# A change to a kernel

A Trainium2 kernel in Tile. Each change is traced through the code before it is run; then its result is given, and at the end why.

## The inputs

From the reference program:

~~~python
D_MODEL = 1024
BATCH = 1
SEQ = 512
DEPTH = 1
NSA_HEADS = 8
NSA_KV_GROUPS = 2
NSA_HEADS_PER_GROUP = NSA_HEADS // NSA_KV_GROUPS
NSA_HEAD_DIM = 64
CMP_BLOCK = 32
CMP_STRIDE = 16
CMP_RATIO = CMP_BLOCK // CMP_STRIDE
CMP_HIDDEN = 256
SLC_BLOCK = 64
SLC_TOPK = 16
WINDOW = 512
Q_BLOCK = 128
GLA_HEADS = 4
GLA_KEY_DIM = 64
GLA_VAL_DIM = 128
GLA_RANK = 16
GLA_TAU = 16.0
GLA_CHUNK = 64
MOE_GROUPS = 4
MOE_EXPERTS_PER_GROUP = 8
MOE_N_EXPERTS = MOE_GROUPS * MOE_EXPERTS_PER_GROUP
MOE_TOPK = 2
MOE_D_FF = 512
ROPE_THETA = 10000.0
EPS = 1e-6
NEG_INF = -1e30
FORCED_SCORE = 1e4
NSA_Q_W = NSA_HEADS * NSA_HEAD_DIM
NSA_KV_W = NSA_KV_GROUPS * NSA_HEAD_DIM
GLA_QK_W = GLA_HEADS * GLA_KEY_DIM
GLA_V_W = GLA_HEADS * GLA_VAL_DIM
IN_SPLITS = (NSA_Q_W,) + (NSA_KV_W,) * 6 + (3 * NSA_HEADS, GLA_QK_W, GLA_QK_W, GLA_V_W, GLA_RANK, GLA_V_W, D_MODEL, D_MODEL)
IN_WIDTH = sum(IN_SPLITS)
kernel_name = "hybrid_nsa_gla_hmoe_block"
~~~

The reference program's inputs, by name, type and shape:

~~~text
x: float32 [1, 512, 1024]
positions: int32 [1, 512]
g_mix: float32 [1, 1024]
w_in: float32 [1, 1024, 4904]
cmp_pos_k: float32 [1, 32, 64]
cmp_w1_k: float32 [1, 2048, 256]
cmp_b1_k: float32 [1, 256]
cmp_w2_k: float32 [1, 256, 64]
cmp_b2_k: float32 [1, 64]
cmp_pos_v: float32 [1, 32, 64]
cmp_w1_v: float32 [1, 2048, 256]
cmp_b1_v: float32 [1, 256]
cmp_w2_v: float32 [1, 256, 64]
cmp_b2_v: float32 [1, 64]
gla_w_a2: float32 [1, 16, 256]
gla_b_a: float32 [1, 256]
gla_norm_g: float32 [1, 512]
w_proj_nsa: float32 [1, 512, 1024]
w_proj_gla: float32 [1, 512, 1024]
w_out: float32 [1, 1024, 1024]
g_ffn: float32 [1, 1024]
w_grp: float32 [1, 1024, 4]
b_grp: float32 [1, 4]
w_exp: float32 [1, 1024, 32]
b_exp: float32 [1, 32]
w_gate: float32 [1, 32, 1024, 512]
w_up: float32 [1, 32, 1024, 512]
w_down: float32 [1, 32, 512, 1024]
g_final: float32 [1024]
~~~

## The kernel

This version passes the check below. Parts that the changes do not touch are left out, as marked.

~~~python
import itertools
import math
from contextlib import ExitStack
import numpy as np
import concourse.bass as bass
import concourse.bacc as bacc
import concourse.tile as tile
from concourse import mybir
from concourse.bass_utils import run_bass_kernel_spmd
F32 = mybir.dt.float32
F32R = mybir.dt.float32r
I32 = mybir.dt.int32
# ... lines 13 to 15 left out
OP = mybir.AluOpType
AX = mybir.AxisListType
PSUM = bass.MemoryType.PSUM
P = 128
T = 512
NT = 4
D = 1024
KD = 8
NE = 32
FF = 512
CAP = 64
EPS = 1e-6
ROOT = D ** -0.5
# ... lines 29 to 31 left out
AHEAD = 2
FILL0 = 5
FILL2 = 62
FIRST = ((0, 1), (1, 1), (2, 1), (3, 1), (4, 2), (6, 2))
WARM = 2
CMPT = (3, 1)
GLA = (3, "w0", "s0", "n0", "w1", 3, "e1", "s1", "n1", 6, "t0", "w2", 2, "e2", "s2", "n2", 5, "t1", "w3", 2, "e3",
       "n3", 5, "t2", 6, "t3")
NSA = (-1, -2, 10, -1, 5, -2, -3, -4, 3, -5, -6, 5, -3, 4, -4, 2, -5, 2, -6, 2, -7, -8, 14, -7, 1, -8, 1,
       -9, -10, 14, -9, 1, -10, 1, -11, -12, 7, -11, 2, -12)
def _w_in_columns():
    r = np.arange
    q = np.concatenate([r(h * 64, h * 64 + 64) for hh in range(4) for h in (hh, hh + 4)])
    chunks = [r(512, 768), r(1304, 1560), r(1560, 1816),
              np.concatenate([r(896, 1024), r(1152, 1280), r(1280, 1304), r(2328, 2344)]),
              r(1816, 2072), r(2072, 2328), r(2344, 2600), r(2600, 2856),
              q[:256], q[256:], np.concatenate([r(768, 896), r(1024, 1152)])]
    chunks += [r(3880 + 256 * i, 4136 + 256 * i) for i in range(4)]
    chunks += [r(2856 + 256 * i, 3112 + 256 * i) for i in range(4)]
# ... lines 51 to 57 stand in the diff
    "M": [("lt", 128), ("wr", 288), ("br", 36), ("i8", 8), ("gffT", 8), ("two", 36)],
}
PK, NPK = {}, {}
for _g, _l in _PACKS.items():
    _o = 0
    for _n, _w in _l:
        PK[_n] = (_g, _o, _w)
        _o += _w
    NPK[_g] = _o
PK_KEEP = PK["invf"][1]
def _levels():
    return [64, 32, 16, 8, 4, 2, 1]
def build(tc, A, dbg=None):
    nc = tc.nc
    dbg = dbg or {}
    top = ExitStack()
    mm = nc.tensor.matmul
    def pool(name, side, stack=None, **kw):
        return (stack or top).enter_context(tc.tile_pool(name=name, bufs=kw.pop("bufs", 1), side=side,
# ... lines 77 to 82 left out
    nc.sync.dma_start(keep, A["pkE"][:, :PK_KEEP])
    packs = {}
    def cst(n):
        g, o, w = PK[n]
        if g == "E":
            return keep[:, o:o + w] if o < PK_KEEP else packs[g][:, o - PK_KEEP:o - PK_KEEP + w]
        return packs[g][:, o:o + w]
    def load_pack(g, p, eng=None):
        o = PK_KEEP if g == "E" else 0
        packs[g] = p.tile([P, NPK[g] - o], F32, name="pk" + g)
        (eng or nc.sync).dma_start(packs[g], A["pk" + g][:, o:])
# ... lines 94 to 99 left out
    ident = cst("ident")
    E = mybir.EngineType
    Ust = ExitStack()
    upool = pool("upool", "left", Ust)
    r1 = pool("r1", "right")
    wst = pool("wst", "right")
# ... lines 106 to 111 left out
    uhi = upool.tile([P, KD, T], F32R, name="uhi")
    ulo = upool.tile([P, KD, T], F32R, name="ulo")
    def split(hi, lo, src, lo_engine=nc.vector, gain=None):
        if gain is None:
            nc.scalar.activation(hi, src, AF.Copy)
            lo_engine.tensor_tensor(lo, src, hi.bitcast(F32), op=OP.subtract)
        else:
            nc.scalar.activation(hi, src, AF.Copy, scale=gain)
            nc.vector.scalar_tensor_tensor(lo, src, gain, hi.bitcast(F32), op0=OP.mult, op1=OP.subtract)
    raws = [0]
    def wload(src, K, n, pieces=2, into=None, raws_in=None, gain=None):
        if into:
            hi, lo = (into[0].tile([P, K * n], F32R, name=nm) for nm in into[1:])
        else:
            hi, lo = (wst.tile([P, K * n], F32R, name=nm, bufs=2) for nm in ("whi", "wlo"))
        s = K * n // pieces
        for i in range(pieces):
            c = slice(i * s, (i + 1) * s)
            if raws_in:
                raw = raws_in.tile([P, s], F32, name=f"raw{i}")
            else:
                raw = wst.tile([P, s], F32, name=f"raw{raws[0] % 3}")
# ... lines 134 to 138 left out
    woff = np.cumsum([0] + [1024 * len(c) for c in CHUNKS]).tolist()
    def zload(c, **kw):
        n = len(CHUNKS[c])
        return wload(A["w_in"][woff[c]:woff[c + 1]].rearrange("(p m) -> p m", p=P), KD, n, **kw)
# ... lines 143 to 145 left out
    def z_tok_steps(w, evac, n=256, per=2, into=None):
        hi, lo = w
        for t0 in range(0, NT, per):
            ps = into[t0] if into and t0 in into else psz.tile([P, per, n], F32, name="z")
            for i in range(per):
                ts = slice((t0 + i) * P, (t0 + i + 1) * P)
                for k in range(KD):
                    mm(ps[:, i], uhi[:, k, ts], hi[:, k], start=k == 0, stop=False)
                    mm(ps[:, i], uhi[:, k, ts], lo[:, k], start=False, stop=False)
                    mm(ps[:, i], ulo[:, k, ts], hi[:, k], start=False, stop=k == KD - 1)
                    yield
            evac(t0, ps)
    def z_T_steps(w, half, evac):
        hi, lo = w
        cs = slice(half * P, half * P + P)
        ps = psz.tile([P, T], F32, name="z")
        for k in range(KD):
            mm(ps, hi[:, k, cs], uhi[:, k], start=k == 0, stop=False)
            mm(ps, lo[:, k, cs], uhi[:, k], start=False, stop=False)
            mm(ps, hi[:, k, cs], ulo[:, k], start=False, stop=k == KD - 1)
            yield
# ... lines 167 to 183 left out
    xTh = [r1.tile([P, 4, T], F32, name=f"s{i}") for i in range(2)]
# ... lines 185 to 190 left out
    nc.scalar.activation(warm, one, AF.Copy)
    c0 = [wst.tile([P, KD, 256], F32R, name=n, bufs=2) for n in ("whi", "wlo")]
    c0src = A["w_in"][:1024 * 256].rearrange("(p m) -> p m", p=P)
    sq = [ep.tile([P, T], F32, name=f"sq{i}") for i in range(4)]
    for k0, n in FIRST:
        ks = slice(k0, k0 + n)
        xk = xTh[k0 // 4][:, k0 % 4:k0 % 4 + n]
        nc.sync.dma_start(xk, A["xT"][:, ks])
        raw = ep.tile([P, n, 256], F32, name=f"c0raw{k0}")
        nc.sync.dma_start(raw, c0src[:, 256 * k0:256 * (k0 + n)])
        g = lambda k: cst("gmix")[:, k:k + 1]
        for k in range(k0, k0 + n):
            nc.scalar.activation(uhi[:, k], xk[:, k - k0], AF.Copy, scale=g(k))
        split(c0[0][:, ks], c0[1][:, ks], raw, nc.vector)
# ... lines 205 to 207 left out
    for i in range(4):
# ... lines 209 to 211 left out
        nc.scalar.activation(sq2, xk[:, 1], AF.Square)
# ... lines 213 to 215 left out
    nc.sync.dma_start(posi, A["pos"])
    load_pack("E", ep)
    zps = psS.tile([P, 2, T], F32, name="S")
    for k in range(KD):
        for half in range(2):
            cs = slice(half * P, half * P + P)
            mm(zps[:, half], c0[0][:, k, cs], uhi[:, k], start=k == 0, stop=False)
            mm(zps[:, half], c0[1][:, k, cs], uhi[:, k], start=False, stop=False)
            mm(zps[:, half], c0[0][:, k, cs], ulo[:, k], start=False, stop=k == KD - 1)
    with tc.high_priority(offset=HP):
        for i in range(1, 4):
            nc.vector.tensor_tensor(sq[0], sq[0], sq[i], op=OP.add)
        ssq = psT.tile([P, NT], F32, name="T")
        for tt in range(NT):
            mm(ssq[:, tt:tt + 1], sq[0][:, tt * P:tt * P + P], one, start=tt == 0, stop=tt == NT - 1, skip_group_check=True)
        ms = ep.tile([P, NT], F32, name="ms")
        nc.vector.tensor_scalar(ms, ssq, 1.0 / D, EPS, op0=OP.mult, op1=OP.add)
        nc.gpsimd.tensor_tensor(rstd, ms, nhalf, op=OP.pow)
    nc.vector.tensor_scalar(sh, rstd, 0.5, None, op0=OP.mult)
    for i, f in enumerate((4.0 / P, 4.0 * EPS)):
# ... lines 236 to 242 left out
    def evac_v(t0, ps):
        nc.scalar.activation(vsw[:, t0], ps[:, 0, :256], AF.Copy, scale=rstd[:, t0:t0 + 1])
        nc.vector.tensor_scalar(ga[:, t0], ps[:, 0, 256:296], rstd[:, t0:t0 + 1], None, op0=OP.mult)
    s3 = psS.tile([P, 2, T], F32, name="S")
    z_tok(w_c3, evac_v, n=296, per=1, into={i: s3[:, i:i + 1, :296] for i in range(2)})
    tp = psT.tile([P, NT, P], F32, name="T")
# ... lines 249 to 263 left out
    rest, parts = two_pi, []
# ... lines 265 to 278 left out
    cs_ = ep.tile([P, 5, 32], F32, name="cs")
# ... lines 280 to 295 left out
    def evac_gv(c0):
        def f(t0, ps):
            for i in range(2):
                nc.scalar.activation(gvv[:, t0 + i, c0:c0 + 256], ps[:, i], AF.Copy,
                                     scale=rstd[:, t0 + i:t0 + i + 1])
# ... lines 301 to 309 left out
    X = []
    for kv, half, pe in ((0, 1, "posv"), (1, 0, "posk")):
# ... lines 312 to 333 left out
        nc.scalar.activation(hx2, hx2, AF.Tanh, scale=math.sqrt(2.0 / math.pi))
        nc.vector.scalar_tensor_tensor(h1, hx2, 1.0, h1, op0=OP.add, op1=OP.mult)
        hT = ep.tile([P, 2, P], F32, name="hT")
        tp = psT.tile([P, NT, P], F32, name="T")
# ... lines 338 to 345 left out
        vp = psT.tile([P, 64], F32, name="T")
# ... lines 347 to 393 left out
        for half in range(2):
            z_T(w, half, ev)
    tp = psT.tile([P, NT, P], F32, name="T")
# ... lines 397 to 409 left out
    tp = psT.tile([P, NT, P], F32, name="T")
# ... lines 411 to 418 left out
        ps = aps[:, hp]
# ... lines 420 to 423 left out
    nc.scalar.activation(t1, t1, AF.Exp, scale=-1.0)
# ... lines 425 to 461 left out
        ps = psS.tile([P, 8, 2, 64], F32, name="S")
# ... lines 463 to 470 left out
    EK = r1.tile([P, 2, 2, T], F32, name="s3")
    Eb, kdT = EK[:, 0], EK[:, 1]
    ebl = gp.tile([P, 2, NT], F32, name="ebl")
    nc.scalar.activation(Eb, b_, AF.Exp, scale=S16)
# ... lines 475 to 480 left out
    nc.scalar.activation(kdT, kdT, AF.Exp, scale=-S16)
# ... lines 482 to 484 left out
        tp = psT.tile([P, NT, P], F32, name="T")
# ... lines 486 to 489 left out
    def evac_gr(c0):
        def f(t0, ps):
            for i in range(2):
                t = t0 + i
                ts = gp.tile([P, 256], F32, name="tr", bufs=2)
                g = Gs[:, t, c0:c0 + 256]
                nc.scalar.activation(ts, ps[:, i], AF.Tanh, scale=sh[:, t:t + 1])
                nc.vector.scalar_tensor_tensor(g, ts, 1.0, ps[:, i], op0=OP.add, op1=OP.mult)
# ... lines 498 to 507 left out
        for half in range(2):
# ... lines 509 to 531 left out
    def finish_q(dst):
        def f(t, a):
            sp = rp["p"].tile([P, 2, 4, 64], F32R, name="sp", bufs=2)
            a4 = a.rearrange("p (h g) d -> p h g d", g=2)
            nc.scalar.activation(sp[:, :, 0::3], a4, AF.Copy)
            nc.vector.tensor_tensor(sp[:, :, 1:3], a4, sp[:, :, 0::3].bitcast(F32), op=OP.subtract)
            yield
            tp = psT.tile([P, NT, P], F32, name="T")
            s8 = sp.bitcast(F32).rearrange("p h s d -> p (h s d)")
            for j in range(4):
                nc.tensor.transpose(tp[:, j], s8[:, j * P:j * P + P], ident)
            nc.scalar.activation(dst()[:, :, t * P:(t + 1) * P], tp, AF.Copy)
        return f
    def finish_k(t, a):
        ts = slice(t * P, t * P + P)
# ... lines 547 to 551 left out
        tp = psT.tile([P, NT, P], F32, name="T")
# ... lines 553 to 555 left out
        tp = psT.tile([P, NT, P], F32, name="T")
# ... lines 557 to 602 left out
        tp = psT.tile([P, NT, P], F32, name="T")
# ... lines 604 to 653 left out
        nc.vector.scalar_tensor_tensor(d, d, 1.0, ps, op0=OP.add, op1=OP.mult)
# ... lines 655 to 661 left out
        nc.vector.scalar_tensor_tensor(d, d, 1.0, ps, op0=OP.add, op1=OP.mult)
# ... lines 663 to 669 left out
    def compressed(tt):
# ... lines 671 to 675 left out
        p2 = wp.tile([P, 4, 2, 62], F32, name="pc")
# ... lines 677 to 680 left out
        wide = lambda t: t[:, :, :, None].to_broadcast([P, 4, 2, NCMP])
        msk = cst("cmpm")[:, tt * 62:tt * 62 + 62].rearrange("p (g n) -> p g n", g=2)
        nc.vector.tensor_tensor(pg, sc[:, :, :, 0], msk[:, None].to_broadcast([P, 4, 2, NCMP]), op=OP.add)
        nc.vector.tensor_tensor(pg, sc[:, :, :, 1], pg, op=OP.add)
        nc.vector.tensor_reduce(mn8, pg, axis=AX.X, op=OP.min)
        nc.vector.tensor_tensor(pg, pg, wide(mn8), op=OP.subtract)
        nc.scalar.activation(pc, pc, AF.Exp, scale=-1.0)
        nc.vector.tensor_reduce(w8, pg, axis=AX.X, op=OP.add)
# ... lines 689 to 692 left out
        if tt == 0:
            nc.vector.tensor_tensor(pc, pc, cst("ok0")[:, None, :].to_broadcast([P, 4, 62]), op=OP.mult)
        nc.scalar.activation(p2[:, :, 0].bitcast(F32R), pc, AF.Copy)
        nc.vector.tensor_tensor(pc.bitcast(F32R), pc, p2[:, :, 0], op=OP.subtract)
        yield
        tp = psT.tile([P, NT, P], F32, name="T")
        for hh in range(4):
            nc.tensor.transpose(tp[:124, hh], p2[:, hh].rearrange("p s n -> p (s n)"), ident)
        pcT = wp.tile([P, 4, P], F32R, name="pcT")
        nc.vector.tensor_copy(pcT[:124], tp[:124])
        yield
        po = po_of[tt] = psO.tile([P, 4, P], F32, name="o")
        for j, n in ((0, 124), (1, 62)):
            mm(po.rearrange("p h q -> p (h q)"), vcBD[j][:n].rearrange("p g d -> p (g d)"),
               pcT[:n].rearrange("p h q -> p (h q)"), start=j == 0, stop=False, skip_group_check=True)
        yield
# ... lines 709 to 711 left out
    def scores(us):
        todo = []
        for tt, br, hp, i, nh, grp in us:
            n = P * (tt + 1)
            sc = grp["sc", i] = psS.tile([P, nh, n], F32, name="S")
            todo += [(sc[:, j], q_(tt, hh, g), kA[:, br, g, :n], kB[:, br, :n], slice(g * 64, g * 64 + 64))
                     for j, (hh, g) in enumerate(heads_of(hp, i, nh))]
# ... lines 719 to 724 left out
    def softmax(tt, br, hp, i, nh, grp):
# ... lines 726 to 732 left out
        for j in range(nh):
            nc.vector.tensor_tensor_reduce(out=sc[:, j], in0=sc[:, j], in1=cst("cm")[:, T - n:], scale=1.0,
                                           scalar=3e38, op0=OP.add, op1=OP.min, accum_out=one_of(0, j))
            nc.scalar.activation(pr[:, j], sc[:, j], AF.Exp, scale=-1.0, bias=one_of(0, j), accum_out=one_of(1, j))
        st3 = grp["st3"]
        nc.vector.reciprocal(st3[:, 2, i:i + nh], st3[:, 1, i:i + nh])
        for j, (hh, g) in enumerate(heads):
# ... lines 740 to 743 left out
    def transposed(tt, i, nh, pr, grp):
# ... lines 745 to 747 left out
        tp = psT.tile([P, nh * kn, P], F32, name="T")
        for j in range(nh):
            for kt in range(kn):
                nc.tensor.transpose(tp[:, j * kn + kt], pr[:, j, kt * P:kt * P + P], ident)
        dst = grp["PT"].rearrange("p a b k q -> p (a b k) q")[:, i * kn:(i + nh) * kn]
        if i // nh % 2:
            nc.scalar.activation(dst, tp, AF.Copy)
        else:
            nc.vector.tensor_copy(dst, tp)
    def values(tt, br, hp, grp):
        for kt in range(tt + 1):
            for g in range(2):
                v0 = br * P + g * 64
                p = grp["PT"][:, g, :, kt] if tt < 2 else grp["PT"][:, :, g, kt]
                mm(po_of[tt][g * 64:g * 64 + 64, 2 * hp:2 * hp + 2], vsw[:, kt, v0:v0 + 64], p,
                   start=False, stop=br == 1 and kt == tt, skip_group_check=True)
    def attended(tt):
# ... lines 765 to 768 left out
        nc.scalar.activation(v(oN["hi"]), po_of[tt], AF.Copy)
        nc.vector.tensor_tensor(v(oN["lo"]), po_of[tt], v(oN["hi"]).bitcast(F32), op=OP.subtract)
    ahead_by(16 - FILL0 - (sum(f for f in NSA if f > 0) - 64), gate3)
    fillers = [(lambda i=i: wload(A["w_pg"][i], 4, 512, pieces=4, gain=lambda k: cst("gng")[:, k:k + 1]), lambda w, i=i: proj_steps(w, oThi, oTlo, evac_yb, i))
# ... lines 773 to 775 left out
    def steps():
        yield from gate3
        for i, (_, run) in enumerate(fillers):
            if i + 1 < len(fillers):
                w.append(fillers[i + 1][0]())
            yield from run(w[i])
# ... lines 782 to 793 left out
    first = [n for n, u in enumerate(units) if not n or units[n - 1][0] != u[0]]
    plan = [FILL0 + 32 * (n + 1) // first[1] for n in range(first[1])]
    rest = len(units) - first[1]
    plan += [FILL0 + 32 + (FILL2 * (n + 1)) // rest for n in range(rest)]
# ... lines 798 to 812 left out
    for n, (tt, br, hp, i, nh, grp) in enumerate(units):
# ... lines 814 to 825 left out
        if i + nh == 4:
# ... lines 827 to 832 left out
            later.append(fin)
# ... lines 834 to 841 left out
    for i in range(2):
        for _ in proj_steps(wload(A["w_pn"][i], 4, 512), oN["hi"], oN["lo"], evac_ya, i):
# ... lines 844 to 849 left out
    Ust.close()
    hpool = pool("hpool", "left")
    h4 = hpool.tile([P, NT, D], F32, name="h")
    h = [h4[:, t] for t in range(NT)]
    nc.sync.dma_start(h4, A["x"].rearrange("(t p) d -> p t d", p=P))
    W8 = hpool.tile([P, NT, NE // 2, 8], F32R, name="W8")
    val = hpool.tile([P, NT, NE], F32, name="val")
    rstd2 = hpool.tile([P, NT], F32, name="rstd2")
    cint = hpool.tile([P, 1], I32, name="cint")
    wk = pool("work", "right")
    RAst = ExitStack()
    ringA = pool("ring", "right", RAst)
    tiles = [(hpool, f"b{i}", 1, 2) for i in (0, 1)]
    tiles += [(ringA, f"a{i}", 1, 2) for i in (3, 4, 5, 6, 7, 9, 10)] + [(wst, "wlo", 2, 2)] * 2
    EARLY = len(tiles)
    tiles += [(ringA, f"a{i}", 1, 2) for i in range(3)]
    for i in (2, 4):
        tiles += [(wst, "whi", 2, 2)] + [(r1, f"s{j}", 1, 2) for j in (i, (i + 1) % 5)]
# ... lines 868 to 874 stand in the diff
                for e in (2 * p, 2 * p + 1):
                    v = A[n][e].rearrange("(p k) f -> p k f", p=P)
                    c = v.shape[1] // 2
                    yield v[:, c * k:c * k + c]
        for p in range(NE // 2):
            yield from rows_of("w_gate", p, range(p > 0, 2))
            yield from rows_of("w_up", p, range(2))
            if p < NE // 2 - 1:
                yield from rows_of("w_gate", p + 1, range(1))
                yield from rows_of("w_down", p, range(2))
        for c0, n in TAIL:
            for e in (NE - 2, NE - 1):
                yield A["w_down"][e].rearrange("(p k) f -> p k f", p=P)[:, :, c0:c0 + n]
    todo = list(pieces())
    ready, at, used, taken, free = {}, [0], [0], [0], [0]
    def load(i, t):
        k, n = todo[i].shape[1:]
        ready[i] = t[:, :k * n].rearrange("p (k f) -> p k f", k=k)
        nc.sync.dma_start(ready[i], todo[i])
    def fetch(count=1):
        for _ in range(count):
            if at[0] == len(todo):
                return
            if used[0] == len(ring) and tiles:
                p_, tag, b, n = tiles.pop(0)
                ring.append(p_.tile([P, n * 1024], F32, name=tag, bufs=b))
# ... lines 901 to 910 left out
    tokc = wk.tile([P, NT], F32, name="tokc")
    nc.gpsimd.iota(tokc, pattern=[[P, NT]], base=-T, channel_multiplier=1, allow_small_or_imprecise_dtypes=True)
    tokr = wk.tile([P, T], F32, name="tokr")
    nc.gpsimd.iota(tokr, pattern=[[1, T]], base=-T, channel_multiplier=0, allow_small_or_imprecise_dtypes=True)
    for i, f in ((3, 1.0), (7, 0.0)):
        nc.gpsimd.tensor_scalar(W8[:, :, :, i], tokc[:, :, None].to_broadcast([P, NT, NE // 2]), f, 1.0, op0=OP.mult, op1=OP.mult)
    dpool = pool("dram", None, bufs=1, space=bass.MemoryType.DRAM)
    hs = dpool.tile([T, D], F32, name="hs")
    ssq2 = wk.tile([P, NT, 5], F32, name="ssq2")
    nc.vector.memset(ssq2[:, :, 4:], EPS)
# ... lines 921 to 924 left out
    vhi = wk.tile([P, 8, P], F32R, name="xb")
    wrs = vhi[:, 4:].rearrange("p a b -> p (a b)")[:, :432].rearrange("p (k n) -> p k n", k=6)
    vhi = vhi[:, :4].rearrange("p (j t) c -> p j t c", j=2)
    vlo = wk.tile([P, 2, 2, P], F32R, name="hdT")
    vT2 = None
    def w_out_done(q, t, ps):
        cq = slice(q * 256, q * 256 + 256)
# ... lines 932 to 934 left out
        yield
        if q < 3 and t % 2:
            yield
        with tc.high_priority(offset=HP):
            tp = psT.tile([P, 2, P], F32, name="T")
            for j in range(2):
                nc.tensor.transpose(tp[:, j], d[:, j * P:j * P + P], ident)
            if q < 3:
                hi, lo = (v[:, :, t // 2] for v in (vhi, vlo))
                nc.scalar.activation(hi, tp, AF.Copy)
                nc.vector.tensor_tensor(lo, tp, hi.bitcast(F32), op=OP.subtract)
            else:
                vT = vT2[:, t // 2]
                if t < 2:
                    nc.scalar.activation(vT, tp, AF.Copy)
                else:
                    nc.vector.tensor_copy(vT, tp)
            jk = psS.tile([P, 256], F32, name="S")
            nc.scalar.activation(jk, d, AF.Square, scale=ROOT, accum_out=ssq2[:, t, q:q + 1])
        yield
        if q < 3:
            if t < 2:
                return
            yield
        for j in range(2):
            k = 2 * q + j
            if q < 3:
                o = lgT[:, t % 2 * 256:t % 2 * 256 + 256]
                mm(o, wrs[:, k], vhi[:, j].rearrange("p t c -> p (t c)"), start=k == 0 and t == 2, stop=False, skip_group_check=True)
                mm(o[:36], wrs[:, k, :36], vlo[:, j].rearrange("p t c -> p (t c)"), start=False, stop=k == 5,
                   skip_group_check=True)
            else:
                mm(lgs[t], vT[:, j], wr8[:, k], start=False, stop=k == KD - 1, skip_group_check=True)
    loads = ExitStack()
    loads.enter_context(tc.manual_schedule(engines={E.SP}))
    raw_out = []
    for q in range(4):
        w3 = A["w_out"][q].rearrange("p (k n) -> p k n", k=KD)
        if q == 0:
            raw_out.append([wst.tile([P, 4, 256], F32, name=f"raw{i}") for i in (0, 2)])
            for kh in range(2):
                nc.sync.dma_start(raw_out[0][kh], w3[:, 4 * kh:4 * kh + 4])
        else:
            raw = ringA.tile([P, KD, 256], F32, name=f"a{q - 1}")
            nc.sync.dma_start(raw, w3)
            raw_out.append([raw[:, :4], raw[:, 4:]])
    for i in range(EARLY):
        if i == 2:
            load_pack("M", wk)
        fetch()
    fetch(2)
    wr8 = cst("wr").rearrange("p (k n) -> p k n", k=KD)
    nc.vector.tensor_tensor(wr8, wr8, cst("gffT")[:, :, None].to_broadcast([P, KD, 36]), op=OP.mult)
    for k, o in enumerate((0, 36)):
        w = wrs[:, :, o:o + 36]
        if k == 0:
            nc.scalar.activation(w, wr8[:, :6], AF.Copy)
        else:
            nc.vector.tensor_tensor(w, wr8[:, :6], wrs[:, :, :36].bitcast(F32), op=OP.subtract)
    tmp, used_ = wk.tile([P, D], F32, name="xa"), [0]
    def temp(*shape):
# ... lines 996 to 999 left out
        return t.rearrange(f"p ({names}) -> p {names}", **dict(zip("abc", shape)))
    sm = temp(9, NT)
    row = lambda i: sm[:, i]
    wide = lambda a, n: a[:, :, None].to_broadcast([P, NT, n])
    tt, red = nc.vector.tensor_tensor, nc.vector.tensor_reduce
# ... lines 1005 to 1009 left out
    for q in range(4):
        with tc.manual_schedule(engines={E.PE} if q < 3 else {E.PE, E.Pool}) if True else ExitStack():
            ps2 = [psz.tile([P, 2, 256], F32, name="z") for _ in range(2)]
            for kh in range(2):
                w = wst.tile([P, 2, 4, 256], F32R, name="whi", bufs=2)
# ... lines 1015 to 1017 left out
                for t in (0, 2, 1, 3):
                    ts = slice(t * P, t * P + P)
                    ps = ps2[t // 2][:, t % 2]
                    for k in range(4):
                        mhi, mlo = (m[:, k, ts] for m in Mt[kh])
                        mm(ps, mhi, w[:, 0, k], start=t % 2 == 0 and kh == 0 and k == 0, stop=False, skip_group_check=True)
                        mm(ps, mhi, w[:, 1, k], start=False, stop=False, skip_group_check=True)
                        mm(ps, mlo, w[:, 0, k], start=False, stop=kh == 1 and k == 3, skip_group_check=True)
                    advance()
                    if q == 3 and kh and t == 0:
                        lgTs = tmp[:72, 512:]
                        nc.vector.tensor_copy(lgTs, lgT)
                        vT2 = wk.tile([P, 2, 2, P], F32, name="hdT")
                    if q == 3 and kh and t == 2:
                        for tt_ in range(NT):
                            c = tt_ % 2 * 256 + tt_ // 2 * P
                            mm(lgs[tt_], lgTs[:, c:c + P], cst("two")[:72], start=tt_ in (0, 3), stop=False, skip_group_check=True)
                    if kh:
                        finishing.append(w_out_done(q, t, ps))
# ... lines 1037 to 1039 left out
            if q == 3:
                with tc.high_priority(offset=HP):
                    for c in (slice(0, 3), slice(3, 4)):
                        red(row(0)[:, c], ssq2[:, c], axis=AX.X, op=OP.add)
                        nc.gpsimd.tensor_tensor(rstd2[:, c], row(0)[:, c], nhalf[:, c], op=OP.pow)
    ps = psS.tile([P, T], F32, name="S")
# ... lines 1046 to 1049 left out
    tmpr = wk.tile([P, 8, P], F32R, name="xb")
    ltr, onr = tmpr[:, 0], tmpr[:, 1]
    nc.gpsimd.tensor_copy(ltr, cst("lt"))
    nc.gpsimd.tensor_copy(onr, one.to_broadcast([P, P]))
    L = temp(NT, 36)
    for t in range(NT):
        nc.vector.scalar_tensor_tensor(L[:, t], lgs[t], rstd2[:, t:t + 1], cst("br"), op0=OP.mult, op1=OP.add)
    Lg = L[:, :, :4]
    iota = cst("i8")
    def first_max(x, n, m, s1, s2):
        red(m, x, axis=AX.X, op=OP.max)
        tt(s1, x, wide(m, n), op=OP.is_equal)
        nc.vector.scalar_tensor_tensor(s1, s1, -100.0, iota[:, None, :n].to_broadcast([P, NT, n]),
                                       op0=OP.mult, op1=OP.add)
        red(row(1), s1, axis=AX.X, op=OP.min)
# ... lines 1065 to 1069 left out
    red(row(3), g4[:, 2], axis=AX.X, op=OP.add)
    gsel = g4[:, 1][:, :, :, None].to_broadcast([P, NT, 4, 8])
# ... lines 1072 to 1074 left out
    red(e8[:, 0], big.rearrange("p t g e -> p t e g"), axis=AX.X, op=OP.add)
# ... lines 1076 to 1080 left out
    tt(e8[:, 2:4], iota[:, None, None].to_broadcast([P, 2, NT, 8]),
       at8[:, :, :2].rearrange("p t c -> p c t")[:, :, :, None].to_broadcast([P, 2, NT, 8]), op=OP.is_equal)
    tt(e8[:, 4], e8[:, 2], e8[:, 3], op=OP.add)
    Sel = tmpr[:, 2].rearrange("p (t g e) -> p t g e", t=NT, g=4)
    over = lambda a: a[:, :, None, :].to_broadcast([P, NT, 4, 8])
# ... lines 1086 to 1088 left out
    rk = psz.tile([P, NT + 1, NE], F32, name="z")
    rkf = rk.rearrange("p t e -> p (t e)")
    mm(rkf[:, :NT * NE], ltr, Sf, start=True, stop=False, skip_group_check=True)
    for t in range(1, NT + 1):
        mm(rkf[:, t * NE:], onr, Sf[:, :(NT + 1 - t) * NE], start=False, stop=t == NT, skip_group_check=True)
# ... lines 1094 to 1106 left out
    for i in range(2):
        for c in range(2):
            nc.gpsimd.tensor_tensor(W8[:, :, :, 4 * i + c].rearrange("p t (g e) -> p t g e", g=4),
                                    parts8[:, i, :, c::2].bitcast(F32)[:, :, None, :].to_broadcast([P, NT, 4, 4]),
                                    g4[:, 1][:, :, :, None].to_broadcast([P, NT, 4, 4]), op=OP.mult)
        nc.gpsimd.tensor_copy(W8[:, :, :, 4 * i + 2], wide(r2[:, i].bitcast(F32), NE // 2))
    slot = cst("slot")
    rows = (slice(0, 64), slice(64, 128))
# ... lines 1115 to 1117 left out
    def one_hot(quad):
        oh = wst.tile([P, NT, 4, CAP], F32R, name="raw2")
        for t in range(NT):
            tt(oh[:, t], slot[:, None, :].to_broadcast([P, 4, CAP]),
               val[:, t, 4 * quad:4 * quad + 4][:, :, None].to_broadcast([P, 4, CAP]), op=OP.is_equal)
        return oh
    with tc.high_priority(offset=HP), tc.manual_schedule(engines={E.DVE}):
        ranks(slice(0, 4))
        oh = one_hot(0)
        ranks(slice(4, NE))
    cmax = wk.tile([P, 1], F32, name="cmax")
    red(cmax, rk[:, NT], axis=AX.X, op=OP.max)
# ... lines 1130 to 1133 left out
    pp = pool("psM", None, PMst, space=PSUM)
# ... lines 1135 to 1138 left out
    def gather_rows(pair):
        nc.gpsimd.indirect_dma_start(out=rows_in, out_offset=None, in_=hs[:, :],
                                     in_offset=bass.IndirectOffsetOnAxis(ap=slots[pair][1][:, :1], axis=0),
                                     bounds_check=T - 1, oob_is_err=False)
    def turn_rows(pair):
        xs[pair] = wk.tile([P, KD, P], F32, name="x" + "ab"[pair % 2])
        tp = pp.tile([P, KD, P], F32, name="y")
        for k in range(KD):
            nc.tensor.transpose(tp[:, k], rows_in[:, k::KD], ident)
        return tp
    def turned(pair, tp):
        for ks in ((slice(0, 4), slice(4, 8)) if pair == 0 else (slice(0, 8),)):
            nc.vector.tensor_tensor(xs[pair][:, ks], tp[:, ks], cst("gff8")[:, ks, None].to_broadcast([P, ks.stop - ks.start, P]), op=OP.mult)
    def first_rows():
        for half in range(2):
            cs = slice(half * 512, half * 512 + 512)
            ps = pp.tile([P, 512], F32, name="cT"[half], bufs=2)
            for t in range(NT):
                mm(ps, fl2(oh[:, t, :2]).bitcast(F32), h[t][:, cs], start=t == 0, stop=t == NT - 1)
            if half == 0:
                nc.scalar.activation(rows_in[:, cs], ps, AF.Copy)
            else:
                nc.vector.tensor_copy(rows_in[:, 512:768], ps[:, :256])
                nc.scalar.activation(rows_in[:, 768:], ps[:, 256:], AF.Copy)
    def slots_of(pair):
        tp = pp.tile([P, 2, 4], F32, name="c", bufs=2)
        for t in range(NT):
            mm(tp.rearrange("p i c -> p (i c)"), fl2(oh[:, t, pair % 2 * 2:pair % 2 * 2 + 2]), W8[:, t, pair],
               start=t == 0, stop=t == NT - 1)
        cw = wk.tile([P, 6], F32, name="cw", bufs=4)
        s4 = cw[:, 2:]
        red(s4, tp.rearrange("p i c -> p c i"), axis=AX.X, op=OP.add)
        nc.vector.tensor_copy(cw[:, 1:2], s4[:, 2:3])
        for i in range(2):
            nc.vector.tensor_tensor(cw[rows[i], 0:1], s4[rows[i], i:i + 1], s4[rows[i], 2:3], op=OP.mult)
        idx = None
        if pair > 0:
            idx = wk.tile([P, 1], I32, name="idx", bufs=2)
            nc.vector.tensor_scalar(idx, s4[:, 3:4], float(T), None, op0=OP.add)
        slots[pair] = cw, idx
    def spread(pair):
        nc.vector.tensor_scalar(ohs.rearrange("p t s -> p (t s)"), tokr, slots[pair][0][:, 5:6], None, op0=OP.is_equal)
    def combine(yh, c0):
        cs = slice(c0, c0 + 512)
        for t in range(NT):
            ps = pp.tile([P, 512], F32, name="ccTT"[t], bufs=2)
            for i, y in enumerate(yh):
                mm(ps, ohs[:, t].bitcast(y.dtype), y, start=i == 0, stop=i == len(yh) - 1)
            tt(acc[t][:, cs], acc[t][:, cs], ps, op=OP.add)
    def scaled(y, cw, c0=0):
        hi, lo = (t[:, c0:c0 + y.shape[1]] for t in (yhi, ylo))
        nc.scalar.activation(hi, y, AF.Copy, scale=cw[:, 0:1])
        nc.vector.scalar_tensor_tensor(lo, y, cw[:, 0:1], hi.bitcast(F32), op0=OP.mult, op1=OP.subtract)
        return hi, lo
    oy = wst.tile([P, 2, 512], F32R, name="raw1")
    ohs, yhi = oy[:, 0].rearrange("p (t s) -> p t s", t=NT), oy[:, 1]
# ... lines 1195 to 1208 stand in the diff
            yield
            yield
            combine(pyh, 512)
            if not last:
                tp = turn_rows(pair + 1)
                spread(pair)
# ... lines 1215 to 1227 stand in the diff
            ps = ab[pair, tag]
            for k in ks:
                if k % 4 == 0:
                    halves[tag] = [weights() for _ in range(2)]
                w = halves[tag]
                for i in range(2):
                    mm(ps[rows[i]], xs[pair][:, k, i * CAP:i * CAP + CAP], w[i][:, k % 4], start=k == 0, stop=k == KD - 1)
# ... lines 1235 to 1240 stand in the diff
            first_rows()
            turned(0, turn_rows(0))
            slots_of(0)
            slots_of(1)
            gather_rows(1)
            for tag, k in [("g", k) for k in range(0, KD, 2)] + [("u", k) for k in range(0, KD, 2)]:
                up_proj(tag, (k, k + 1))
                if (tag, k) == ("u", 4):
                    turned(1, turn_rows(1))
            cw = slots[0][0]
            ylo = wk.tile([P, 512], F32R, name="hdT")
        else:
            cw = slots[pair][0]
            between = rest_of(*before)
            for tag, k in [("g", k) for k in range(4, KD, 2)] + [("u", k) for k in range(0, KD, 2)]:
                up_proj(tag, (k, k + 1))
                next(between, None)
        sl = wk.tile([P, FF], F32, name="pkM")
        nc.scalar.activation(sl, ab[pair, "g"], AF.Silu, scale=cw[:, 1:2])
        if not last:
            tt(sl, sl, ab[pair, "u"], op=OP.mult)
            up_proj("g", range(4), pair + 1)
# ... lines 1263 to 1266 left out
        if not last:
            tp = pp.tile([P, 4, P], F32, name="T", bufs=2)
            for j in range(4):
                nc.tensor.transpose(tp[:, j], sl[:, j::4], ident)
            hdT = sl.rearrange("p (j s) -> p j s", j=4)
            nc.vector.tensor_copy(hdT[:, :2], tp[:, :2])
            nc.scalar.activation(hdT[:, 2:], tp[:, 2:], AF.Copy)
            if 0 < pair < NE // 2 - 2:
                slots_of(pair + 2)
            if pair == 0:
                oh = one_hot(1)
            y = pp.tile([P, D], F32, name="y")
            for j in range(4):
                if j % 2 == 0:
                    w = [weights() for _ in range(2)]
                for half in range(2):
                    hs_ = slice(half * 512, half * 512 + 512)
# ... lines 1284 to 1286 left out
                    refill()
                if j == 1 and pair + 2 < NE // 2:
                    if pair == 0:
                        slots_of(2)
                    gather_rows(pair + 2)
                    if pair % 2 and pair + 3 < NE // 2:
                        oh = one_hot((pair + 3) // 2)
            if pair == 0:
                spread(0)
            order.close()
            before = (cw, y, scaled(y[:, :512], cw))
        else:
            hdT = wk.tile([P, 4, P], F32, name="xb")
            for j in range(4):
                tt(sl[:, j::4], sl[:, j::4], ab[pair, "u"][:, j::4], op=OP.mult)
                tp = pp.tile([P, P], F32, name="Tc"[j % 2], bufs=2)
                nc.tensor.transpose(tp, sl[:, j::4], ident)
                if j % 2:
# ... lines 1305 to 1398 stand in the diff
    Ost = ExitStack()
    op_ = pool("over", "left", Ost)
    oq = pool("psV", None, Ost, bufs=2, space=PSUM)
    nmax = nc.values_load(cint[0:1, 0:1], min_val=0, max_val=T)
    with tc.If(nmax > CAP):
        wov = op_.tile([P, NT, NE], F32, name="wov")
        w16 = lambda t: t.rearrange("p t (c i) -> p t c i", i=2)
        wf = W8.bitcast(F32)
        wsum = op_.tile([P, NT, NE], F32, name="wsum")
        nc.vector.tensor_tensor(w16(wsum), wf[:, :, :, :2], wf[:, :, :, 4:6], op=OP.add)
        nc.vector.scalar_tensor_tensor(wov, val, CAP - 1000.0, wsum, op0=OP.is_ge, op1=OP.mult)
        vT4 = [wst.tile([P, 4, T], F32, name=n, bufs=2) for n in ("whi", "wlo")]
        vf = r1.tile([P, KD, P], F32, name="s2")
        for t in range(NT):
            hx = wst.tile([P, D], F32, name="raw0")
            nc.sync.dma_start(hx, hs[t * P:(t + 1) * P, :])
            nc.vector.tensor_scalar(vf, hx.rearrange("p (a k) -> p k a", k=KD), rstd2[:, t:t + 1], None, op0=OP.mult)
            for k0 in (0, 4):
                tp = oq.tile([P, NT, P], F32, name="a")
                for k in range(4):
                    nc.tensor.transpose(tp[:, k], vf[:, k0 + k], ident)
                nc.vector.tensor_tensor(vT4[k0 // 4][:, :, t * P:t * P + P], tp,
                                        cst("gff8")[:, k0:k0 + 4, None].to_broadcast([P, 4, P]), op=OP.mult)
        with tc.For_i(0, NE) as e:
            W = {}
            for n, k in (("w_gate", KD), ("w_up", KD), ("w_down", 4)):
                W[n] = op_.tile([P, k, 4096 // k], F32, name=n)
                nc.sync.dma_start(W[n], A[n][bass.ds(e, 1)].rearrange("o (p k) f -> p (o k) f", p=P))
            wc = op_.tile([P, NT], F32, name="wc")
            nc.vector.tensor_copy(wc[:, :, None], wov[:, :, bass.ds(e, 1)])
            hd4 = r1.tile([P, 4, T], F32, name="s0")
            for j in range(4):
                a = oq.tile([P, T], F32, name="a")
                b = oq.tile([P, T], F32, name="b")
                for k in range(KD):
                    mm(a, W["w_gate"][:, k, j::4], vT4[k // 4][:, k % 4], start=k == 0, stop=k == KD - 1)
                for k in range(KD):
                    mm(b, W["w_up"][:, k, j::4], vT4[k // 4][:, k % 4], start=k == 0, stop=k == KD - 1)
                nc.scalar.activation(hd4[:, j], a, AF.Silu)
                nc.vector.tensor_tensor(hd4[:, j], hd4[:, j], b, op=OP.mult)
            for t in range(NT):
                for half in range(2):
                    hs = slice(half * 512, half * 512 + 512)
                    a = oq.tile([P, T], F32, name="a")
                    for j in range(4):
                        mm(a, hd4[:, j, t * P:t * P + P], W["w_down"][:, j, hs], start=j == 0, stop=j == 3)
# ... lines 1445 to 1453 stand in the diff
    top.close()
def pack(inputs):
    f = lambda n: np.ascontiguousarray(np.asarray(inputs[n]))
    x = f("x")[0]
    d = {"x": x, "xT": np.ascontiguousarray(x.T.reshape(KD, P, T).transpose(1, 0, 2))}
    w_in = f("w_in")[0]
    d["w_in"] = np.concatenate([np.ascontiguousarray(
        w_in[:, c].reshape(KD, P, len(c)).transpose(1, 0, 2)).reshape(-1) for c in CHUNKS])
    pos = f("positions")[0]
    pi = np.zeros((P, 5), pos.dtype)
    pi[:, :4] = pos.reshape(NT, P).T
# ... lines 1465 to 1470 stand in the diff
    d["w_pg"] = halves(f("w_proj_gla")[0].reshape(4, P, D).transpose(1, 0, 2))
    wo = f("w_out")[0].reshape(KD, P, 4, 256).transpose(2, 1, 0, 3)
    d["w_out"] = np.ascontiguousarray(wo).reshape(4, P, -1)
    for n in "kv":
        d["w1" + n] = np.ascontiguousarray(f("cmp_w1_" + n)[0].reshape(16, P, 256).transpose(1, 0, 2))
    pk = {g: np.zeros((P, n), np.float32) for g, n in NPK.items()}
    def put(n, a):
        g, o, w = PK[n]
        a = np.asarray(a)
        pk[g][:a.shape[0], o:o + w] = a.reshape(a.shape[0], w)
    put("gmix", f("g_mix")[0].reshape(KD, P).T)
    put("ba", f("gla_b_a")[0].reshape(2, P).T)
    for n in "kv":
        put("pos" + n, f("cmp_pos_" + n)[0].reshape(16, 2, 64).transpose(1, 2, 0).reshape(P, 16))
        put("b2" + n, np.repeat(f("cmp_b2_" + n), P, 0))
        put("w2" + n, f("cmp_w2_" + n)[0].reshape(2, P, 64).transpose(1, 0, 2))
    put("b1", np.repeat(np.stack([f("cmp_b1_v")[0], f("cmp_b1_k")[0]]), 64, 0))
    put("wa2", np.concatenate([f("gla_w_a2")[0]] * 3))
# ... lines 1489 to 1495 stand in the diff
    put("hmask", np.stack([i < 64, i >= 64], 1))
    half = np.arange(32, dtype=np.float32) / np.float32(32)
    inv = (np.float32(1) / np.float32(10000.0) ** half).astype(np.float32)
    put("invf", np.repeat(inv[None], P, 0))
    row = i % 62
    put("rowmask", np.stack([row < 31, row >= 31], 1))
    put("scan", np.repeat((np.arange(T) % P != 0)[None], P, 0))
    n62 = np.arange(62) % 31
    ok = (16 * n62[None, None] + 31) <= (np.arange(NT)[None, :, None] * P + i[:, None, None])
    put("cmpm", np.where(ok, 0.0, BIG).astype(np.float32))
    put("ok0", ok[:, 0])
    cm = np.zeros((P, T), np.float32)
    cm[:, 384:] = np.where(i[None] <= i[:, None], 0.0, BIG)
    put("cm", cm)
    put("gng", f("gla_norm_g")[0].reshape(4, P).T)
    put("lt", i[:, None] < i[None])
    put("slot", np.repeat(np.arange(64)[None] - 1000.0, P, 0))
    put("i8", np.repeat(np.arange(8)[None] * 1.0, P, 0))
    put("two", np.concatenate([np.eye(36)] * 2))
# ... lines 1515 to 1519 left out
def kernel(**inputs):
# ... lines 1521 to 1523 left out
    A = {n[3:]: nc.dram_tensor(n, a.shape, mybir.dt.from_np(a.dtype), kind="ExternalInput").ap()
         for n, a in arrays.items()}
    A["out"] = nc.dram_tensor("out", (T, D), F32, kind="ExternalOutput").ap()
    with tile.TileContext(nc, schedule_with_timeline_sim=True) as tc:
        build(tc, A)
    r = run_bass_kernel_spmd(nc, [arrays], core_ids=[0])
    return r.results[0]["out"].reshape(1, T, D)
~~~

## The check

Each version is built for the chip and then run in the instruction-level simulator with its race detector on. The run must end, and the outputs must be finite and agree with the reference within bounds. A version can fail by a data race, a semaphore race, a deadlock, NaN or inf, wrong values, a read of memory that it has not written, or a refusal by the build. The simulator fills memory that was never written with NaN and refuses most reads of bytes that still belong to an earlier tile. Tile gives a tile its slot at its first write; tiles of one tag take their slots in the order in which the code first writes them, while other ready work may be reordered; a deadlock over slots is found when the kernel is built.

## Change 1, to the kernel above

~~~diff
--- before.py
+++ after.py
@@ -51,7 +51,7 @@
     return chunks
 CHUNKS = _w_in_columns()
 _PACKS = {
-    "E": [("gmix", 8), ("ident", 128), ("slot", 64), ("gff8", 8), ("gfT", 8), ("invf", 32), ("rowmask", 2), ("posv", 16), ("posk", 16),
+    "E": [("gmix", 8), ("ident", 128), ("slot", 64), ("gff8", 8), ("invf", 32), ("rowmask", 2), ("posv", 16), ("posk", 16),
           ("b1", 256), ("b2v", 64), ("b2k", 64), ("w2v", 128), ("w2k", 128)],
     "G": [("ba", 2), ("hmask", 2), ("wa2", 256), ("scan", 512)],
     "A": [("cmpm", 248), ("ok0", 62), ("cm", 512), ("gng", 4)],
@@ -868,7 +868,7 @@
     tiles[EARLY:EARLY] = [(r1, "s5", 1, 2), (r1, "s1", 1, 2)]
     SLOTS = len(tiles)
     ring = []
-    TAIL = ((0, 256), (256, 256), (512, 256), (768, 128), (896, 128))
+    TAIL = ((0, 512), (512, 256), (768, 256))
     def pieces():
         def rows_of(n, p, ks):
             for k in ks:
@@ -1195,14 +1195,13 @@
     ylo = None
     acc = h
     rows_in = wst.tile([P, D], F32, name="raw0")
-    before = gfin = None
+    before = None
     slots, xs = {}, {}
     ab, halves = {}, {}
     loads.enter_context(tc.manual_schedule(engines={E.PE}))
     for pair in range(NE // 2):
         last = pair == NE // 2 - 1
         def rest_of(pcw, py, pyh, pair=pair, last=last):
-            nonlocal gfin
             combine(pyh, 0)
             pyh = scaled(py[:, 512:], pcw)
             yield
@@ -1215,13 +1214,6 @@
                 turned(pair + 1, tp)
                 return
             spread(pair)
-            yield
-            gfin = wst.tile([P, D], F32, name="raw2")
-            for half in range(2):
-                ps = pp.tile([P, 4, P], F32, name="c", bufs=2)
-                for j in range(4):
-                    mm(ps[:, j], cst("gfT")[:, 4 * half + j:4 * half + j + 1].to_broadcast([P, P]), ident, start=True, stop=True)
-                nc.scalar.activation(gfin[:, half * 512:half * 512 + 512], ps.rearrange("p j c -> p (j c)"), AF.Copy)
         def up_proj(tag, ks, pair=pair):
             if 0 in ks:
                 ab[pair, tag] = pp.tile([P, FF], F32, name=tag)
@@ -1235,6 +1227,9 @@
                 if k % 4 == 3:
                     refill()
         order = ExitStack()
+        if pair == NE // 2 - 2:
+            gfin = wst.tile([P, D], F32, name="raw2")
+            nc.sync.dma_start(gfin, A["gfin"])
         if pair == 0:
             order.enter_context(tc.manual_schedule(engines={E.Activation, E.DVE}))
         if pair == 0:
@@ -1305,94 +1300,84 @@
                     nc.scalar.activation(hdT[:, j], tp, AF.Copy)
                 else:
                     nc.vector.tensor_copy(hdT[:, j], tp)
-            ss3 = wk.tile([P, NT, 5], F32, name="ss3")
-            nc.vector.memset(ss3[:, :, 2:3], EPS)
+            ss3 = wk.tile([P, NT, 3], F32, name="ss3")
+            nc.vector.memset(ss3[:, :, 1:2], EPS)
             rs3 = wk.tile([P, 2, NT], F32, name="rs3")
-            gh2 = [r1.tile([P, 2, D], F32, name=n) for n in ("s3", "s4")]
+            gh2 = [ringA.tile([P, 2, D], F32, name=n) for n in ("a3", "a4")]
             gh = [gh2[t // 2][:, t % 2] for t in range(NT)]
             def scale_of(t):
                 ts = slice(t, t + 1)
-                for i in (3, 4):
-                    nc.gpsimd.tensor_tensor(rs3[:, 0, ts], rs3[:, 0, ts], ss3[:, t, i:i + 1], op=OP.add)
+                nc.gpsimd.tensor_tensor(rs3[:, 0, ts], rs3[:, 0, ts], ss3[:, t, 2:], op=OP.add)
                 nc.gpsimd.tensor_tensor(rs3[:, 1, ts], rs3[:, 0, ts], nhalf[:, ts], op=OP.pow)
                 return rs3[:, 1, ts]
             def down(i):
-                yt = pp.tile([P, TAIL[i][1]], F32, name="guygu"[i])
+                c0, n = TAIL[i]
+                yt = pp.tile([P, n], F32, name="guy"[i])
                 w = [weights() for _ in range(2)]
                 for j in range(4):
                     for r in range(2):
                         mm(yt[rows[r]], hdT[:, j, rows[r]], w[r][:, j], start=j == 0, stop=j == 3)
-                o = slice(TAIL[i][0] % 512, TAIL[i][0] % 512 + TAIL[i][1])
-                nc.scalar.activation(yhi[:, o], yt, AF.Copy, scale=cw[:, 0:1])
-                def rest():
+                o = slice(c0 % 512, c0 % 512 + n)
+                def high():
+                    nc.scalar.activation(yhi[:, o], yt, AF.Copy, scale=cw[:, 0:1])
+                def low():
                     nc.vector.scalar_tensor_tensor(ylo[:, o], yt, cw[:, 0:1], yhi[:, o].bitcast(F32), op0=OP.mult, op1=OP.subtract)
-                return rest
-            def spread_out(q, tag, ts):
+                return high, low
+            def spread_out(i, tags, per):
+                c0, n = TAIL[i]
+                o = slice(c0 % 512, c0 % 512 + n)
                 out = []
-                for t in ts:
-                    ps = pp.tile([P, 256], F32, name=tag, bufs=2)
-                    for i, y in enumerate((yhi, ylo)):
-                        mm(ps, ohs[:, t].bitcast(y.dtype), y[:, q % 2 * 256:q % 2 * 256 + 256], start=i == 0, stop=i == 1)
-                    out.append(ps)
+                for t in range(NT):
+                    if t % per == 0:
+                        ps = pp.tile([P, per, n], F32, name=tags[t], **({} if tags[t] in "guy" else dict(bufs=2)))
+                    for v, y in enumerate((yhi, ylo)):
+                        mm(ps[:, t % per], ohs[:, t].bitcast(y.dtype), y[:, o], start=v == t % per == 0,
+                           stop=v == 1 and t % per == per - 1, skip_group_check=True)
+                    out.append(ps[:, t % per])
                 return out
-            def add_of(t, q, ps):
-                cs = slice(q * 256, q * 256 + 256)
+            def add_of(i, t, ps):
+                cs = slice(TAIL[i][0], sum(TAIL[i]))
                 tt(acc[t][:, cs], acc[t][:, cs], ps, op=OP.add)
-                if q < 2:
-                    nc.gpsimd.tensor_tensor(gh[t][:, cs], acc[t][:, cs], gfin[:, cs], op=OP.mult)
-            def square(t, q):
-                cs = slice(q * 256, q * 256 + 256)
-                jk = wk.tile([P, 256], F32, name="pkM")
-                i = q + q // 2
-                nc.scalar.activation(jk, acc[t][:, cs], AF.Square, scale=ROOT, accum_out=ss3[:, t, i:i + 1])
+            def square(t, half):
+                jk = wk.tile([P, 512], F32, name="pkM")
+                nc.scalar.activation(jk, acc[t][:, 512 * half:512 * half + 512], AF.Square, scale=ROOT,
+                                     accum_out=ss3[:, t, 2 * half:2 * half + 1])
             def scaled_out(t, r):
+                nc.scalar.activation(gh[t][:, :512], gh[t][:, :512], AF.Copy, scale=r)
                 nc.vector.scalar_tensor_tensor(gh[t][:, 512:], acc[t][:, 512:], r, gfin[:, 512:], op0=OP.mult, op1=OP.mult)
-                nc.scalar.activation(gh[t][:, :512], gh[t][:, :512], AF.Copy, scale=r)
                 nc.sync.dma_start(A["out"][t * P:(t + 1) * P, :], gh[t])
             loads.enter_context(tc.manual_schedule(engines={E.Activation, E.DVE}))
-            down(0)()
-            low = down(1)
-            q0 = spread_out(0, "c", (0, 1)) + spread_out(0, "T", (2, 3))
+            high, low = down(0)
+            high(), low()
+            high, low = down(1)
+            p0 = spread_out(0, "ccTT", 1)
+            high1, low1 = down(2)
+            high()
             for t in range(NT):
-                add_of(t, 0, q0[t])
+                add_of(0, t, p0[t])
+                nc.gpsimd.tensor_tensor(gh[t][:, :512], acc[t][:, :512], gfin[:, :512], op=OP.mult)
+                if t == 0:
+                    low()
                 square(t, 0)
                 if t == 1:
-                    low()
-            low = down(2)
-            q1 = spread_out(1, "c", (0, 1)) + spread_out(1, "T", (2, 3))
+                    high1()
+            low1()
+            p1 = spread_out(1, "ccTT", 2)
+            p2 = spread_out(2, "gguu", 2)
+            red(rs3[:, 0], ss3[:, :, :2], axis=AX.X, op=OP.add)
             for t in range(NT):
-                add_of(t, 1, q1[t])
-            low()
+                add_of(1, t, p1[t])
+            add_of(2, 0, p2[0])
             square(0, 1)
-            down(3)()
+            add_of(2, 1, p2[1])
             square(1, 1)
-            low = down(4)
-            q2 = spread_out(2, "c", (0, 1))
-            low()
-            add_of(0, 2, q2[0])
-            square(2, 1)
-            square(3, 1)
-            square(0, 2)
-            add_of(1, 2, q2[1])
-            q3 = spread_out(3, "T", (0, 1))
-            red(rs3[:, 0], ss3[:, :, :3], axis=AX.X, op=OP.add)
-            q2 += spread_out(2, "c", (2, 3))
-            q3 += spread_out(3, "T", (2, 3))
-            add_of(0, 3, q3[0])
-            square(0, 3)
-            r = scale_of(0)
-            square(1, 2)
             for t in range(NT):
-                if t + 1 < NT:
-                    add_of(t + 1, 3, q3[t + 1])
-                    square(t + 1, 3)
+                r = scale_of(t)
                 if t + 2 < NT:
-                    add_of(t + 2, 2, q2[t + 2])
+                    add_of(2, t + 2, p2[t + 2])
                 scaled_out(t, r)
-                if t + 1 < NT:
-                    r = scale_of(t + 1)
                 if t + 2 < NT:
-                    square(t + 2, 2)
+                    square(t + 2, 1)
     loads.close()
     PMst.close()
     RAst.close()
@@ -1445,9 +1430,8 @@
                     nc.vector.scalar_tensor_tensor(acc[t][:, hs], a, wc[:, t:t + 1], acc[t][:, hs], op0=OP.mult, op1=OP.add)
         for t in range(NT):
             nc.vector.tensor_tensor(gh[t], acc[t], gfin, op=OP.mult)
-            nc.scalar.activation(acc[t], acc[t], AF.Square, scale=ROOT, accum_out=ss3[:, t, 4:])
-            nc.vector.memset(ss3[:, t, 3:4], 0.0)
-            nc.vector.tensor_copy(rs3[:, 0, t:t + 1], ss3[:, t, 2:3])
+            nc.scalar.activation(acc[t], acc[t], AF.Square, scale=ROOT, accum_out=ss3[:, t, 2:])
+            nc.vector.tensor_copy(rs3[:, 0, t:t + 1], ss3[:, t, 1:2])
             nc.vector.tensor_scalar(gh[t], gh[t], scale_of(t), None, op0=OP.mult)
             nc.sync.dma_start(A["out"][t * P:(t + 1) * P, :], gh[t])
     Ost.close()
@@ -1465,6 +1449,7 @@
     for g in range(2):
         pi[64 + g * 31:64 + g * 31 + 31, 4] = pos[16 * np.arange(31) + 31]
     d["pos"] = pi
+    d["gfin"] = np.repeat(f("g_final")[None], P, 0)
     wpn = f("w_proj_nsa")[0].reshape(2, 4, 64, D).transpose(0, 2, 1, 3).reshape(P, 4, D)
     halves = lambda w: np.ascontiguousarray(np.stack([w[:, :, :512], w[:, :, 512:]])).reshape(2, P, -1)
     d["w_pn"] = halves(wpn)
@@ -1489,7 +1474,6 @@
     put("wr", np.concatenate([f("w_grp")[0], f("w_exp")[0]], 1).reshape(KD, P, 36).transpose(1, 0, 2))
     put("gff8", f("g_ffn")[0].reshape(P, KD))
     put("gffT", f("g_ffn")[0].reshape(KD, P).T)
-    put("gfT", f("g_final").reshape(KD, P).T)
     put("br", np.repeat(np.concatenate([f("b_grp")[0], f("b_exp")[0]])[None], P, 0))
     i = np.arange(P)
     put("ident", np.eye(P))
~~~

### Trace

1. The hunks in order.
- `_PACKS["E"]` loses `gfT` (8 columns); `PK_KEEP` and later offsets shrink by 8.
- `TAIL` becomes widths 512, 256, 256; two fewer groups of `w_down` pieces.
- `rest_of` loses the PE-built `gfin` (PSUM tag "c", `wst` tag "raw2").
- At pair 14, `gfin` [128, 1024] on `wst` tag "raw2" is loaded by `nc.sync.dma_start`.
- Last pair: `ss3` has 3 columns, `gh2` moves to `ringA` tags "a3", "a4"; `down`, `spread_out`, `add_of`, `square` are rewritten over PSUM tags g, u, y, c, T.
- The `If` branch re-indexes `ss3`.
- `pack` adds `d["gfin"]` and drops `put("gfT")`.

2. The pack. Offsets come from the `PK` loop, so `keep` and `load_pack` follow. The only printed reader of `cst("gfT")` is removed with it. The removed code reshaped `g_final` to (8, 128), 1024 values; the other gains are indexed `[0]`, this one is not, so it is one-dimensional. `np.repeat(...[None], P, 0)` gives [128, 1024], the shape of the tile. Closed.

3. Weight pieces. `w_down[e]` is [512, 1024], viewed as [128, 4, 1024]. Slice (0, 512) gives `k * n` = 2048 values. A ring tile is `[P, n * 1024]` with n = 2, so 2048: `t[:, :k * n]` fits exactly. Slices of 256 give 1024 values. `pieces` yields 3 × 2 = 6 tail pieces; `down(0)`, `down(1)`, `down(2)` each call `weights()` twice, 6 in all, in order. The moving operand `w[r][:, j]` is 512 columns, the limit of one bank.

4. Does the `gfin` DMA deadlock the SP queue? Tag "raw2" has one slot. Its previous holder is `oh`. `oh = one_hot((pair + 3) // 2)` runs for odd pair with `pair + 3 < 16`: the last call is at pair 11, `one_hot(7)`. `slots_of(pair + 2)` runs for `0 < pair < 14`, so the last reader is `slots_of(15)` in pair 13. The new tile is written at the top of pair 14, after every reader in program order. SP is under `manual_schedule`; the DMA waits for those matmuls, which need only weights fetched in earlier pairs, issued ahead of it. No cycle. No later `raw2` tile is made, so `gfin` survives into the `If` branch. `gfin` is now a local of `build`, assigned before its readers run. The removed `yield` in `rest_of` is harmless: six `next(between, None)` calls still exhaust the generator, so `spread(15)` runs before the tail. The removed block took its PE-to-ACT waits on "c" tiles with it.

5. Does moving `gh2` to "a3" and "a4" overwrite weights still to be read? `EARLY` is 2 + 7 + 2 = 11. With the two inserted at `EARLY`, three more `ringA` tiles and 2 × 3, `SLOTS` = 22. Ring order: b0, b1, a3, a4, a5, a6, a7, a9, a10, wlo, wlo, s5, s1, a0, a1, a2, whi, s2, s3, whi, s4, s0. The piece count: pair 0 yields 4 + 4 + 2 + 4 = 14; pairs 1 to 14 yield 2 + 4 + 2 + 4 = 12 each, 168; pair 15 yields 2 + 4 = 6; the tail 6. Total 194. Piece 182 to 183 are gate, 184 to 187 up, 188 to 193 the tail. The slot choice sits in lines 901 to 910, left out. A rotation over 22 would put pieces 188 to 193 at 12 to 17 (s1, a0, a1, a2, whi, s2), 186 and 187 at 10 and 11; then a3 and a4 (2, 3) last hold pieces 178 and 179, `w_down` of pair 14. The old tail, pieces 188 to 197, reached s3 and s4 at 194 and 196, 128-wide slices read by `down(3)` and `down(4)`. That is arithmetic under an assumption, not a finding. What the printed lines do show: a new tile of tag "a3" waits for the release of the ring tile, so the only danger is a slot deadlock. The first write to `gh[0]` comes after `down(0)`, `down(1)` and `down(2)` are all issued on PE. `down(2)` needs tag "y", freed by `rest_of` of pair 14, and none of the three depends on `gh`. So every weight read can finish before `gh` is written, whichever slot holds it. Size 2 × 1024 × 4 = 8192 bytes equals the ring tile; `bufs` 1 matches.

6. PSUM banks. g 1, u 1, y 2, c 2, T 2: 8. New tiles: `yt` 512, 256, 256 columns; p0 [P, 1, 512]; p1, p2 [P, 2, 256] = 2048 bytes. None grows a tag. In `spread_out(1, "ccTT", 2)`, `tags[0]` = c and `tags[2]` = T; in `spread_out(2, "gguu", 2)`, g and u, without `bufs=2`, as their other tiles.

7. Slot order. `yt0` on g waits for Silu to read `ab[15, "g"]`; `yt1` on u for the four `tt(sl...)`. p0 takes c, c, T, T after the transposes are copied out. p1[c] needs p0[0] released by `add_of(0, 0)`, and `high()`, `low()` of `down(1)`. DVE order: low0, add(0,0), low of down 1, add(0,1..3), low1, `red`, adds. ACT order: high0, high of down 1, square(0,0), square(1,0), high1, square(2,0), square(3,0). p2[g] needs `yt0` released (low0), p2[u] needs `yt1` released (low at t = 0). Every wait points backward in program order.

8. `yhi`/`ylo` reuse. Both are 512 wide. `down(0)` fills 0:512, and p0 reads it. `high()` of `down(1)` writes `o` = 0:256 and is called after `spread_out(0, ...)`; `high1` writes 768 % 512 = 256:512, also later. Splitting `high` from the matmuls keeps the write after the read in program order, and Tile orders it. `low1()` precedes p1 and p2.

9. Accumulation flags. `start=v == t % per == 0` is a chained comparison: true only for v = 0 and `t % per` = 0. With per = 2: t = 0, v = 0 clears the written bits of the bank and writes columns 0:256; v = 1 adds; t = 1, v = 0 finds columns 256:512 clear and overwrites; v = 1 adds. The Trainium skill, "PSUM — Partial Sum Buffer", gives this idiom for groups on disjoint columns. All 128 partitions are written by the first matmul. In `down`, the two experts write partitions 0:64 and 64:128, different quadrants, each with its own start.

10. Norm sums. `ss3` column 0 is `square(t, 0)`, column 1 EPS, column 2 `square(t, 1)`. `red` over `:2` comes after all four first squares. `square(0, 1)` follows add(1,0) and add(2,0); likewise t = 1; `square(2, 1)` is issued in trip 0 after `add_of(2, 2)`, before `scale_of(2)`; trip 1 does t = 3. `jk` [P, 512] on "pkM" equals the size of `sl`, whose readers are the earlier transposes. GpSimd touches only SBUF: `gh`, `acc`, `gfin`, `rs3`, `ss3`, `nhalf`. `scaled_out` scales 0:512 and writes 512:1024, so the DMA reads a fully written row.

11. `If` branch: `rs3` = EPS from column 1, plus the full-row square in column 2, added once. Right.

12. No fault was found. The riskiest new access is the `gh` write into "a3"/"a4"; it is closed by `high1, low1 = down(2)` standing ahead of the first `nc.gpsimd.tensor_tensor(gh[t][:, :512], ...)`. The version should pass.

Verdict before the run: it passes the check (chance of passing: 80 in 100).

### Result

The version deadlocked.

~~~text
DeadlockException: Deadlock detected!
  line 1511, in kernel: with tile.TileContext(nc, schedule_with_timeline_sim=True) as tc:
~~~

## Trying a fix

The message names only the exit of `TileContext`, where the schedule is built, and no tile. Step 5 stopped at the last pair. `gh2` now comes from `ringA` tags "a3" and "a4", but `RAst.close()` ends `ringA` before the `If` branch, where `gh[t]` is written, scaled and sent out. The pool's space is handed on: `over` opens on the left after the close, and its three `W[n]` tiles alone take 48 KiB per partition, so it likely reaches the freed bytes. Its first writes there wait for the release of `gh2`, while that release waits for accesses later in the same block. A repair can keep `gh` in a pool that outlives `If`. `r1` is open until `top.close()`, and the branch takes only "s2" and "s0" of it. `gfin` (`wst`), `ss3` and `rs3` (`wk`) already outlive it.

~~~diff
--- before.py
+++ after.py
@@ -1304,5 +1304,5 @@
             nc.vector.memset(ss3[:, :, 1:2], EPS)
             rs3 = wk.tile([P, 2, NT], F32, name="rs3")
-            gh2 = [ringA.tile([P, 2, D], F32, name=n) for n in ("a3", "a4")]
+            gh2 = [r1.tile([P, 2, D], F32, name=n) for n in ("s3", "s4")]
             gh = [gh2[t // 2][:, t % 2] for t in range(NT)]
             def scale_of(t):
~~~

The `gh` tiles then stay live in `r1`, and closing `ringA` waits for nothing inside `If`. Tags "s3" and "s4" have the same 8192 bytes and belonged to `gh2` before the change. Their ring tiles are read by PE no later than `down(2)`, which stands before the first `gh` write, so no new slot cycle should appear. The remaining risk is a second deadlock or a value fault in the rewritten tail, hidden by this one; the recount of PSUM tags shows none. Chance of passing: 88 in 100.

The patched version passed the check.

The pass confirms that taking `gh2` out of `ringA` removes the deadlock. It does not show which bytes of "over" met the freed space, a point the try marked as likely. The message names no tile, and the body of `pool`, which bears on where tiles are placed, is partly left out, so the cycle itself is inferred from the order of the printed lines. The patched version was not run on a chip. The patch cures the fault and adds no order. It gives up one part of the change, the move to "a3" and "a4". Closing `RAst` after the branch is another place, untried, and would need room for both pools.

## Why change 1 failed

`gh2` is still used after the `close()` of its pool. Closing the pool lets later tiles be placed on its bytes, but the first write of such a tile waits for the last use of the earlier tile there. If that last use depends on that first write, as the uses of `gh[t]` depend through `acc[t]` on the writes of `W[n]`, neither can go first. An access after `close()` need not deadlock; keeping every access before `close()` avoids the question. Before the change the `If` lines were safe, because `gh2` sat on `r1`, which closes at `top.close()`.

On a chip. The build stops while the instructions are being ordered, so no program exists and nothing reaches a chip.

The trace in hindsight. Step 5 asked only when the new tiles get their slots: "the only danger is a slot deadlock". It treated a tile of `ringA` as if it lived as long as one of `r1`, and never listed the last access of `gh`. Step 11 visited the `If` branch, checked only `rs3` and `ss3`, and ended "Right", passing over the three printed lines there that use `gh[t]`. No step visited `RAst.close()`.

The printed code showed it: `ringA = pool("ring", "right", RAst)` against `r1 = pool("r1", "right")` on `top`, and `RAst.close()`, in the diff's own context, ahead of `with tc.If(nmax > CAP)`. Step 12 named the right tiles as riskiest, but looked only at their first write in the tail; its claim that the access "is closed" does not hold for the uses in the branch. The counts hold on recount: 22 slots, 194 pieces, 8 banks, last `one_hot` at pair 11.

To carry over. When a tile moves to another pool, find that pool's `close()` and look for accesses of the tile after it, including those in a later `tc.If` branch. If there are any, moving the tile or the `close()` so that every access stands before the `close()` removes this risk.
